# A change to a kernel

A Trainium2 kernel in Tile. Each change is traced through the code before it is run; then its result is given, and at the end why.

## The inputs

From the reference program:

~~~python
D_MODEL = 1024
BATCH = 1
SEQ = 512
DEPTH = 2
GRID_W = 64
CTX_LEN = 256
SSD_HEADS = 16
SSD_HEAD_DIM = 64
SSD_INNER = SSD_HEADS * SSD_HEAD_DIM
SSD_GROUPS = 2
SSD_STATE = 128
SSD_CONV = 5
SSD_CHUNK = 128
SSD_XBC = SSD_INNER + 2 * SSD_GROUPS * SSD_STATE
HG_HEADS = 8
HG_DK = 128
HG_DV = D_MODEL // HG_HEADS
HG_INNER_K = HG_HEADS * HG_DK
HG_INNER_V = HG_HEADS * HG_DV
HG_CHUNK = 64
IN_SIZES = (SSD_INNER, SSD_XBC, 2 * SSD_HEADS, HG_INNER_K, 2 * HG_INNER_K, HG_INNER_V, HG_INNER_V)
IN_TOTAL = sum(IN_SIZES)
MIX_OUT = SSD_INNER + HG_INNER_V
CONF_KERNEL = 31
D_FF = 2816
FFN_CONV = 3
N_EVEN = (DEPTH + 1) // 2
N_ODD = DEPTH // 2
ALPHA = (2 * DEPTH) ** 0.25
BETA = (8 * DEPTH) ** -0.25
EPS = 1e-5
F32 = jnp.float32
kernel_name = 'hybrid_ssd_hgrn2_conformer_dit_trunk'
_first_inputs = setup_inputs
_narrow_inputs = setup_inputs
~~~

The reference program's inputs, by name, type and shape:

~~~text
x: float32 [1, 512, 1024]
c: float32 [1, 1024]
ctx: float32 [1, 256, 1024]
c_ctx: float32 [1024]
ada_w: float32 [2, 1024, 6144]
ada_b: float32 [2, 6144]
post_ln_g: float32 [2, 2, 1024]
post_ln_b: float32 [2, 2, 1024]
mix_w_in: float32 [1, 1024, 7712]
ssd_conv_w: float32 [1, 5, 1536]
ssd_conv_b: float32 [1, 1536]
ssd_dt_bias: float32 [1, 2, 16]
ssd_a_log: float32 [1, 2, 16]
ssd_d: float32 [1, 16]
ssd_norm_w: float32 [1, 1024]
hg_lb_raw: float32 [1, 1024]
hg_norm_w: float32 [1, 1024]
mix_w_out: float32 [1, 2048, 1024]
conf_w1: float32 [1, 1024, 2048]
conf_b1: float32 [1, 2048]
conf_dw_w: float32 [1, 31, 1024]
conf_dw_b: float32 [1, 1024]
conf_ln_g: float32 [1, 1024]
conf_ln_b: float32 [1, 1024]
conf_w2: float32 [1, 1024, 1024]
conf_b2: float32 [1, 1024]
ffn_w_up: float32 [2, 1024, 5632]
ffn_conv_w: float32 [2, 3, 3, 2816]
ffn_conv_b: float32 [2, 2816]
ffn_w_down: float32 [2, 2816, 1024]
~~~

## The kernel

This version passes the check below. Parts that the changes do not touch are left out, as marked.

~~~python
from contextlib import ExitStack, nullcontext
import numpy as np
import concourse.bass as bass
import concourse.tile as tile
from concourse import mybir
F32 = mybir.dt.float32
F32R = mybir.dt.float32r
BF16 = mybir.dt.bfloat16
I32 = mybir.dt.int32
AF = mybir.ActivationFunctionType
ALU = mybir.AluOpType
AX = mybir.AxisListType
PSUM = bass.MemoryType.PSUM
P = 128
D = 1024
KT = D // P
T = 512
TC = 256
NCH = T // P
NCC = TC // P
H = 16
HD = 64
GH = 8
DFF = 2816
FT = DFF // P
DEPTH = 2
GW = 64
GR = T // GW
ALPHA = (2 * DEPTH) ** 0.25
EPS = 1e-5
KC = 31
C_Z = 0
C_XS = 1024
C_B = 2048
C_C = 2304
C_DT = 2560
C_Q = 2592
C_F = 3616
C_V = 5664
C_G = 6688
GRP = 3
HALVES = ((0, T // 2), (T // 2, T))
def weight_blocks():
    order = []
    def fm(w, col, kt=KT):
        order.extend((w, k * P, col) for k in range(kt))
    def tm(w, col, n, kt=KT):
        order.extend((w, k * P, col + j * P) for k in range(kt) for j in range(n))
    for k in range(KT):
        order.extend(("win", k * P, c) for c in (C_C, C_C + P, C_B, C_B + P, C_Q, C_Q + P))
    for i in range(3):
        tm("win", C_Z + i * 2 * P, 2)
    for i in range(2):
        fm("win", C_B + i * P)
    for g in range(2):
        for i in range(4):
            fm("win", C_XS + (g * 4 + i) * P)
        if g == 0:
            for i in range(3, 4):
                tm("win", C_Z + i * 2 * P, 2)
    for hp in range(4):
        tm("win", C_V + hp * 2 * P, 2)
        for h in (2 * hp, 2 * hp + 1):
            if h >= 2:
                fm("win", C_Q + h * P)
            fm("win", C_F + h * P)
            fm("win", C_F + (8 + h) * P)
    for half in range(2):
        tm("win", C_G + half * 512, 4)
    order.extend(("wout", k * P, i * P) for k in range(16) for i in range(5))
    for i in range(5, KT):
        fm("wout", i * P, 16)
    def pairs(w, second, n):
        cols = [c for i in range(n) for c in (second + i * P, i * P)]
        order.extend((w, k * P, c) for k in range(KT) for c in cols[:GRP])
        for c in cols[GRP:]:
            fm(w, c)
    def ffn(layer):
        pairs(f"up{layer}", DFF, FT)
        for i in range(KT):
            fm(f"dn{layer}", i * P, FT)
    ffn(0)
    pairs("cw1", D, KT)
    order.extend(("cw2", k * P, i * P) for k in range(KT) for i in range(5))
    for i in range(5, KT):
        fm("cw2", i * P)
    ffn(1)
    return order
ORDER = weight_blocks()
WB = 8
NWT = (len(ORDER) + WB - 1) // WB
PCOL = {}
def _cols():
    n = 0
    for name, cnt in (
        ("adab", DEPTH * 6 * 8), ("plg", 32), ("plb", 32), ("xcw", 60), ("xcb", 12), ("snw", 8), ("hnw", 8),
        ("cb1", 16), ("cdw", KC * 8), ("cdb", 8), ("clg", 8), ("clb", 8), ("cb2", 8),
        ("fcw", DEPTH * 9 * FT), ("fcb", DEPTH * FT),
    ):
        PCOL[name] = n
        n += cnt
    return n
NPC = _cols()
R_C, R_CC, R_DTB, R_AL, R_D = 0, 1024, 2048, 2080, 2112
NROW = 2128
def ap(t, off, dims):
    a = t[:]
    return bass.AP(tensor=a.tensor, offset=a.offset + off, ap=[list(a.ap[0])] + [list(d) for d in dims])
class Stop(Exception):
    pass
class Net:
    def __init__(self, tc, A, O, dbg=None, upto=None):
        self.tc, self.nc, self.A, self.O = tc, tc.nc, A, O
        self.dbg, self.upto = dbg or {}, upto
        self.es = ExitStack()
        self.stacks = []
        self.wpos = 0
        self.wtiles = []
        self.after = None
    def stack(self):
        s = ExitStack()
        self.stacks.append(s)
        return s
    def pool(self, name, bufs=1, space=None, side=None):
        kw = {"space": space} if space is not None else {}
        if side:
            kw["side"] = side
        return self.tc.tile_pool(name=name, bufs=bufs, reuse_waits="tile", **kw)
    def dump(self, name, t):
        if name in self.dbg:
            self.nc.sync.dma_start(out=self.dbg[name], in_=t)
    LA = 2
    def _wload(self):
        i = len(self.wtiles)
        nc = self.nc
        raw = self.wraw.tile([P, WB * P], F32, tag="wraw", name=f"wraw{i}")
        nc.sync.dma_start(out=raw, in_=self.A["wst"][i])
        hi = self.whi.tile([P, WB * P], F32R, tag="whi", name=f"whi{i}")
        nc.scalar.copy(hi, raw)
        lo = self.wlo.tile([P, WB * P], F32R, tag="wlo", name=f"wlo{i}")
        nc.vector.tensor_tensor(out=lo, in0=raw, in1=hi.bitcast(F32), op=ALU.subtract)
        self.wtiles.append((hi, lo))
    def wblock(self, expect, n=1):
        p = self.wpos
        assert ORDER[p] == expect, (ORDER[p], expect)
        self.wpos += n
        i, j = divmod(p, WB)
        assert j + n <= WB
        self.prefetch(i + 1 + self.LA)
        hi, lo = self.wtiles[i]
        return hi[:, j * P:(j + n) * P], lo[:, j * P:(j + n) * P]
    def prefetch(self, upto=None):
        if upto is None:
            upto = -(-self.wpos // WB) + 3
        while len(self.wtiles) < min(NWT, upto):
            self._wload()
    def mm3w(self, ps, w, a, start, stop):
        mm = self.nc.tensor.matmul
        mm(ps, w[0], a[0], start=start, stop=False)
        mm(ps, w[0], a[1], start=False, stop=False)
        mm(ps, w[1], a[0], start=False, stop=stop)
    def mm3a(self, ps, a, w, start, stop):
        mm = self.nc.tensor.matmul
        mm(ps, a[0], w[0], start=start, stop=False)
        mm(ps, a[0], w[1], start=False, stop=False)
        mm(ps, a[1], w[0], start=False, stop=stop)
    def fm(self, pool, w, col, act, kt=KT, tag="mm", n=T, also=None):
        ps = pool.tile([P, n], F32, tag=tag, name="ps")
        ps2 = pool.tile([P, also[1]], F32, tag=tag, name="ps2") if also else None
        blocks = [self.wblock((w, k * P, col)) for k in range(kt)]
        for k in range(kt):
            self.mm3w(ps, blocks[k], act(k), k == 0, k == kt - 1)
        if also:
            for k in range(kt):
                self.mm3w(ps2, blocks[k], also[0](k), k == 0, k == kt - 1)
        return (ps, ps2) if also else ps
    def pc(self, name, i):
        c = PCOL[name] + i
        return self.pcol[:, c:c + 1]
    def rsqrt(self, y, v, tmp, itmp):
        ve = self.nc.vector
        ve.tensor_scalar(out=itmp, in0=v.bitcast(I32), scalar1=1, scalar2=None, op0=ALU.logical_shift_right)
        ve.tensor_scalar(out=y.bitcast(I32), in0=itmp, scalar1=-1.0, scalar2=float(0x5F3759DF), op0=ALU.mult, op1=ALU.add)
        for _ in range(3):
            ve.tensor_tensor(out=tmp, in0=y, in1=y, op=ALU.mult)
            ve.scalar_tensor_tensor(out=tmp, in0=tmp, scalar=-0.5, in1=v, op0=ALU.mult, op1=ALU.mult)
            ve.scalar_tensor_tensor(out=y, in0=tmp, scalar=1.5, in1=y, op0=ALU.add, op1=ALU.mult)
    def ada(self, layer, j, i, cond=None, out=None, raw=None):
        nc = self.nc
        n = layer * 48 + j * 8 + i
        if raw is None:
            raw = self.adap.tile([P, D], F32, tag="ada", name=f"ada{n}")
            nc.sync.dma_start(out=raw, in_=self.A["adaw"][n])
        col = self.mod[:, n:n + 1] if out is None else out
        junk = self.adap.tile([P, D], BF16, tag="junk", name="junk", bufs=2)
        nc.vector.tensor_tensor_reduce(out=junk, in0=raw, in1=self.sc if cond is None else cond, scale=1.0,
                                       scalar=self.pc("adab", n), op0=ALU.mult, op1=ALU.add, accum_out=col)
        return raw
    def ada_some(self, n):
        with self.tc.issue_after(self.after.ins) if self.after is not None else nullcontext():
            for _ in range(n):
                if self.ada_todo:
                    self.ada(*self.ada_todo.pop(0))
    def modc(self, layer, j, i=None):
        b = layer * 48 + j * 8
        return self.mod[:, b:b + 8] if i is None else self.mod[:, b + i:b + i + 1]
    def run(self):
        nc, tc, es, A = self.nc, self.tc, self.es, self.A
        with es:
            cst = es.enter_context(self.pool("cst"))
            self.cst = cst
            self.pcol = cst.tile([P, NPC], F32, name="pcol")
            self.mod = cst.tile([P, DEPTH * 48], F32, name="mod")
            self.tri = cst.tile([P, 5 * P], F32, name="tri")
            self.ident = self.tri[:, 0:P]
            self.le, self.ge, self.gt, self.lt = (self.tri[:, (1 + i) * P:(2 + i) * P] for i in range(4))
            self.ones = cst.tile([P, P], F32, name="ones")
            self.sc = cst.tile([P, D], F32, name="sc")
            self.tb2 = cst.tile([P, 8], F32, name="tb2")
# ... lines 220 to 234 left out
    def stop(self, name):
        if self.upto == name:
            raise Stop
    def modulated(self, x, s1, sh, hi, lo, tmp):
        nc = self.nc
        nc.scalar.activation(out=hi, in_=x, func=AF.Identity, bias=sh, scale=s1)
        nc.vector.tensor_scalar(out=tmp, in0=x, scalar1=s1, scalar2=sh, op0=ALU.mult, op1=ALU.add)
        nc.vector.tensor_tensor(out=lo, in0=tmp, in1=hi.bitcast(F32), op=ALU.subtract)
    def conv5(self, ps, n, ci, tmps, out=None):
        nc = self.nc
        acc = tmps.tile([P, n], F32, tag=f"cacc{n}", name="cacc")
        nc.scalar.activation(out=acc, in_=ps, func=AF.Identity, bias=self.pc("xcb", ci), scale=self.pc("xcw", 2 * 12 + ci))
        for tap in (0, 1, 3, 4):
            d = tap - 2
            t0, t1 = max(0, -d), n - max(0, d)
            nc.vector.scalar_tensor_tensor(out=acc[:, t0:t1], in0=ps[:, t0 + d:t1 + d], scalar=self.pc("xcw", tap * 12 + ci),
                                           in1=acc[:, t0:t1], op0=ALU.mult, op1=ALU.add)
        out = acc if out is None else out
        nc.scalar.activation(out=out, in_=acc, func=AF.Silu)
        return out
    def to_tokens(self, src, dst, n, mi):
        nc = self.nc
        pt = mi.tile([P, n, P], F32, tag="mi", name="pt")
        for c in range(n):
            nc.tensor.transpose(pt[:, c, :], src[:, c * P:(c + 1) * P], self.ident)
        nc.scalar.copy(dst, pt)
    def mixer(self):
# ... lines 262 to 264 left out
        hhi = h0.tile([P, KT, T], F32R, name="hhi")
        hlo = h0.tile([P, KT, T], F32R, name="hlo")
        bc = mx.enter_context(self.pool("bc"))
        y = bc.tile([P, NCH, D], F32, name="y")
        gq = self.stack()
        hc = gq.enter_context(self.pool("hc"))
        chi = hc.tile([P, KT, TC], F32R, name="chi")
        clo = hc.tile([P, KT, TC], F32R, name="clo")
        act = lambda k: (hhi[:, k, :], hlo[:, k, :])
        actc = (lambda k: (chi[:, k, :], clo[:, k, :]), TC)
        acth = lambda k, c: ((hhi[:, k, c * P:(c + 1) * P], hlo[:, k, c * P:(c + 1) * P]) if c < NCH else
                             (chi[:, k, (c - NCH) * P:(c - NCH + 1) * P], clo[:, k, (c - NCH) * P:(c - NCH + 1) * P]))
        qs = hc.tile([P, 2, T], F32, name="qs")
        rows = hc.tile([P, NROW - R_DTB], F32, name="rows")
        ss = self.stack()
        sz = ss.enter_context(self.pool("sz")).tile([P, NCH, D], F32, name="sz")
        bp = ss.enter_context(self.pool("bp"))
        bfm = bp.tile([P, 2, T], F32, name="bfm")
        cfm = bp.tile([P, 2, T], F32, name="cfm")
        btok = bp.tile([P, 2, NCH + NCC, P], F32, name="btok")
        smod = self.cst.tile([P, 24], F32, name="smod")
        modx = self.cst.tile([P, 16], F32, name="modx")
        st = self.stack()
        tmps = st.enter_context(self.pool("st", 2))
        KEEP = 4
        self.adap = st.enter_context(self.pool("adap", 2 * KEEP + 2))
        raws = {}
        with self.pool("pst", 1, PSUM) as pst, self.pool("pst2", 2, PSUM) as mi0:
            scc = tmps.tile([P, D], F32, name="scc", bufs=1)
            nc.scalar.activation(out=self.sc, in_=self.sc, func=AF.Silu)
            banks = [pst.tile([P, T], F32, name=f"b{m}") for m in range(6)]
            cols = (C_C, C_C + P, C_B, C_B + P, C_Q, C_Q + P)
            for k in range(KT):
                raws[k] = self.ada(0, 1, k), self.ada(0, 0, k)
                xk = tmps.tile([P, T], F32, tag="xk", name="xk", bufs=3)
                dma = nc.sync.dma_start(out=xk, in_=A["xT"][k])
                nc.vector.tensor_scalar_add(smod[:, k:k + 1], self.modc(0, 1, k), 1.0)
                tmp = tmps.tile([P, T], F32, tag="htmp", name="htmp")
                self.modulated(xk, smod[:, k:k + 1], self.modc(0, 0, k), hhi[:, k, :], hlo[:, k, :], tmp)
                for m in range(6):
                    self.mm3w(banks[m], self.wblock(("win", k * P, cols[m])), act(k), k == 0, k == KT - 1)
            with self.tc.issue_after(dma.ins):
                nc.sync.dma_start(out=self.pcol[:, DEPTH * 48:], in_=A["pcol"][:, DEPTH * 48:])
# ... lines 308 to 315 left out
            for k in reversed(range(KT)):
                kept = raws[k] if k >= KT - KEEP else (None, None)
                self.ada(0, 1, k, scc, modx[:, 8 + k:9 + k], kept[0])
                self.ada(0, 0, k, scc, modx[:, k:k + 1], kept[1])
                xk = tmps.tile([P, TC], F32, tag="xk", name="xk", bufs=3)
                nc.sync.dma_start(out=xk, in_=A["ctxT"][k])
                nc.vector.tensor_scalar_add(smod[:, 8 + k:9 + k], modx[:, 8 + k:9 + k], 1.0)
                tmp = tmps.tile([P, TC], F32, tag="htmp", name="htmp")
# ... lines 324 to 335 left out
        mm = psx.enter_context(self.pool("mm", 3, PSUM))
# ... lines 337 to 339 left out
        dx = self.stack()
        dts = self.dt_stage(act, actc, sp, dx.enter_context(self.pool("dtx", 1)), mm, mi, rows)
        dx.close()
        tmps = ss.enter_context(self.pool("sst", 2))
        dt, a, ef, dtot, wdec = dts
        self.dump("dt", dt)
        for g in range(2):
            ps = mm.tile([P, TC], F32, tag="mm", name="ps")
            for k in range(KT):
                self.mm3w(ps, self.wblock(("win", k * P, C_B + g * P)), actc[0](k), k == 0, k == KT - 1)
            bcf = self.conv5(ps, TC, 8 + g, tmps)
            self.to_tokens(bcf, btok[:, g, NCH:, :], NCC, mi)
        for g in range(2):
            xct = sp.tile([P, NCC, 512], F32, tag="xct", name="xct")
            for i in range(4):
                ps, ps2 = self.fm(mm, "win", C_XS + (g * 4 + i) * P, act, also=actc)
                xf = self.conv5(ps, T, g * 4 + i, tmps)
                self.to_tokens(xf, y[:, :, (g * 4 + i) * P:(g * 4 + i + 1) * P], NCH, mi)
# ... lines 358 to 368 left out
        o = ox.enter_context(self.pool("o", side="right")).tile([P, NCH, D], F32, name="o")
        gl = self.stack()
        gp = gl.enter_context(self.pool("gla", 1))
        self.msk = gp.tile([P, 7 * P], I32, name="msk")
        nc.sync.dma_start(out=self.msk, in_=A["msk"])
        gd = gl.enter_context(self.pool("gla2", 2))
        for hp in range(4):
            v = gd.tile([P, NCH + NCC, 2 * P], F32, tag="v", name="v")
            blocks = [self.wblock(("win", k * P, C_V + hp * 2 * P), 2) for k in range(KT)]
            for c in range(0, NCH + NCC, 2):
                ps = mm.tile([P, 2, 2 * P], F32, tag="mm", name="psv")
                for j in range(2):
                    for k in range(KT):
                        self.mm3a(ps[:, j, :], acth(k, c + j), blocks[k], k == 0, k == KT - 1)
                nc.scalar.copy(v[:, c:c + 2, :], ps)
            for h in (2 * hp, 2 * hp + 1):
                self.gla(h, v[:, :, (h % 2) * P:(h % 2 + 1) * P], act, actc, qs, o, gp, gd, mm, lv, mi)
        self.dump("o", o)
        gl.close()
# ... lines 388 to 391 left out
    def dt_stage(self, act, actc, sp, sx, mm, mi, rows):
        nc = self.nc
        NC6 = NCH + NCC
        wd = sx.tile([P, KT, 32], F32, name="wd")
        nc.gpsimd.dma_start(out=wd, in_=self.A["wdt"])
        wh = sx.tile([P, KT, 32], F32R, name="wh")
        wl = sx.tile([P, KT, 32], F32R, name="wl")
        nc.scalar.copy(wh, wd)
        nc.vector.tensor_tensor(out=wl, in0=wd, in1=wh.bitcast(F32), op=ALU.subtract)
        dfm = sx.tile([32, T + TC], F32, name="dfm")
        for a_, n, off in ((act, T, 0), (actc[0], TC, T)):
            ps = mm.tile([P, n], F32, tag="mm", name="ps")
            for k in range(KT):
                self.mm3w(ps[:32, :], (wh[:, k, :], wl[:, k, :]), a_(k), k == 0, k == KT - 1)
            nc.scalar.copy(dfm[:, off:off + n], ps[:32, :])
        pt = mi.tile([P, NC6, 32], F32, tag="mi", name="ptd")
        for c in range(NC6):
            nc.tensor.transpose(pt[:, c, :], dfm[:, c * P:(c + 1) * P], self.ident[:32, :32])
        x = sx.tile([P, NC6, 32], F32, name="dtx")
        nc.vector.tensor_tensor(out=x, in0=pt, in1=ap(rows, 0, [[0, NC6], [1, 32]]), op=ALU.add)
        e = sx.tile([P, NC6, 32], F32, name="dte")
        z = sx.tile([P, NC6, 32], F32, name="dtz")
        pw = sx.tile([P, NC6, 32], F32, name="dtp")
# ... lines 415 to 425 left out
        dt = sp.tile([P, NC6, 2, H], F32, name="dt")
        nc.vector.scalar_tensor_tensor(out=dt[:].rearrange("p c d h -> p c (d h)"), in0=pw, scalar=2.0, in1=x, op0=ALU.mult, op1=ALU.add)
        ea = sx.tile([P, 32], F32, name="ea")
        nc.scalar.activation(out=ea, in_=rows[:, R_AL - R_DTB:R_AL - R_DTB + 32], func=AF.Exp)
        a = sp.tile([P, NC6, 2, H], F32, name="a")
# ... lines 431 to 433 left out
        p1 = mi.tile([P, 4, NC6, H], F32, tag="mi", name="p1")
        p2 = mi.tile([P, 2, NC6, H], F32, tag="mi", name="p2")
# ... lines 436 to 440 left out
        ef = sp.tile([P, 4, NC6, H], F32, name="ef")
        dtot = sp.tile([P, 2, NC6, H], F32, name="dtot")
        nc.scalar.activation(out=ef, in_=p1, func=AF.Exp)
        nc.scalar.activation(out=dtot, in_=p2, func=AF.Exp)
        wdec = sp.tile([P, 2, NC6, H], F32, name="wdec")
# ... lines 446 to 450 left out
    def zproj(self, i, sz, acth, pool, tag):
        blocks = [self.wblock(("win", k * P, C_Z + i * 2 * P), 2) for k in range(KT)]
        for c in range(0, NCH, 2):
            ps = pool.tile([P, 2, 2 * P], F32, tag=tag, name="psz")
            for j in range(2):
                for k in range(KT):
                    self.mm3a(ps[:, j, :], acth(k, c + j), blocks[k], k == 0, k == KT - 1)
            self.nc.scalar.activation(out=sz[:, c:c + 2, i * 2 * P:(i + 1) * 2 * P], in_=ps, func=AF.Silu)
    def rstd(self, pool, ssq, n, cnt):
        v, r, t = (pool.tile([P, n], F32, tag=f"{x}{n}", name=x) for x in ("v", "r", "t"))
        it = pool.tile([P, n], I32, tag=f"i{n}", name="it")
        self.nc.vector.tensor_scalar(out=v, in0=ssq, scalar1=1.0 / cnt, scalar2=EPS, op0=ALU.mult, op1=ALU.add)
        self.rsqrt(r, v, t, it)
        return r
    def ssd(self, g, y, xct, bfm, cfm, btok, dts, rows, sz, sp, tmps, lv, mi):
        nc = self.nc
        dt, a, ef, dtot, wdec = dts
        NC6 = NCH + NCC
        ch = lambda t, d, c: t[:, d, c, g * GH:(g + 1) * GH]
        heads = lambda t: t.rearrange("p (h d) -> p h d", h=GH)
        def bch(t, n):
            return bass.AP(tensor=t.tensor, offset=t.offset, ap=[list(t.ap[0]), [1, t.shape[1]], [0, n]])
        def weigh(c, d):
            src = y[:, c, g * 512:(g + 1) * 512] if c < NCH else xct[:, c - NCH, :]
            xd = tmps.tile([P, 512], F32, tag="xd", name="xd")
            nc.vector.tensor_tensor(out=heads(xd[:]), in0=heads(src), in1=bch(ch(wdec, d, c), HD), op=ALU.mult)
            return xd
        def carry(new, old, u, d, c):
            tmp = tmps.tile([P, 512], F32, tag="ctmp", name="ctmp", bufs=1)
            nc.vector.tensor_tensor(out=heads(tmp[:]), in0=heads(old), in1=bch(ch(dtot, d, c), HD), op=ALU.mult)
            nc.vector.tensor_tensor(out=new, in0=tmp, in1=u, op=ALU.add)
        sb = sp.tile([P, NCH, 512], F32, tag="sb", name="sb")
        sf = tmps.tile([P, 512], F32, tag="sf", name="sf")
        for d, dst in ((0, sf[:]), (1, sb[:, NCH - 1, :])):
            u = mi.tile([P, 512], F32, tag="mi", name="u0")
# ... lines 486 to 489 left out
        for c in range(NCH - 1, 0, -1):
            u = mi.tile([P, 512], F32, tag="mi", name="u")
            nc.tensor.matmul(u, btok[:, g, c, :], weigh(c, 1), start=True, stop=True)
            carry(sb[:, c - 1, :], sb[:, c, :], u, 1, c)
        pcb = lv.tile([P, NCH, P], F32, tag="lv", name="pcb")
        for c in range(NCH):
            nc.tensor.matmul(pcb[:, c, :], bfm[:, g, c * P:(c + 1) * P], cfm[:, g, c * P:(c + 1) * P], start=True, stop=True)
        cbm = sp.tile([P, 2, NCH, P], F32, tag="cbm", name="cbm")
# ... lines 498 to 500 left out
        ssq = tmps.tile([P, NCH], F32, tag="ssq", name="ssq")
        for c in range(NCH):
            yp = mi.tile([P, 512], F32, tag="mi", name="yp")
            for hq in range(2):
                h0 = g * GH + hq * 4
                r = tmps.tile([P, 2, 4, P], F32, tag="r", name="r", bufs=1)
                seg = lv.tile([P, 4, P], F32, tag="lv", name="seg")
# ... lines 508 to 512 left out
                e = tmps.tile([P, 4, P], F32, tag="e", name="e")
                nc.scalar.activation(out=e, in_=seg, func=AF.Exp)
                w = tmps.tile([P, 4, P], F32, tag="w", name="w")
# ... lines 516 to 520 left out
                for j in range(4):
                    hh = hq * 4 + j
                    nc.tensor.matmul(yp[:, hh * HD:(hh + 1) * HD], e[:, j, :], y[:, c, (g * GH + hh) * HD:(g * GH + hh + 1) * HD], start=True, stop=True)
            xd = weigh(c, 0) if c < NCH - 1 else None
            offs = []
            for d in range(2):
                po = mi.tile([P, 512], F32, tag="mi", name="po")
                nc.tensor.matmul(po, cfm[:, g, c * P:(c + 1) * P], sf if d == 0 else sb[:, c, :], start=True, stop=True)
                t = tmps.tile([P, 512], F32, tag="yo", name="yo")
# ... lines 530 to 539 left out
            if xd is not None:
                u = mi.tile([P, 512], F32, tag="mi", name="u")
                nc.tensor.matmul(u, btok[:, g, c, :], xd, start=True, stop=True)
                sf2 = tmps.tile([P, 512], F32, tag="sf", name="sf")
# ... lines 544 to 549 left out
    def gla(self, h, v, act, actc, qs, o, gp, gd, mm, lv, mi):
        nc = self.nc
        TT = nc.vector.tensor_tensor
        f = gd.tile([P, 2, T], F32, tag="f", name="f")
        kq = gd.tile([P, 4, T], F32, tag="kq", name="kq")
        fc = gd.tile([P, 2, TC], F32, tag="fc", name="fc", bufs=1)
        kc = gd.tile([P, 2, TC], F32, tag="kc", name="kc", bufs=1)
        q = qs[:, h % 2, :]
        if h >= 2:
            ps = self.fm(mm, "win", C_Q + h * P, act)
            nc.scalar.activation(out=q, in_=ps, func=AF.Silu)
        for d in range(2):
            ps, ps2 = self.fm(mm, "win", C_F + (8 * d + h) * P, act, also=actc)
            nc.scalar.activation(out=f[:, d, :], in_=ps, func=AF.Sigmoid)
            nc.scalar.activation(out=kq[:, d, :], in_=ps, func=AF.Sigmoid, scale=-1.0)
# ... lines 565 to 567 left out
        while m < TC:
# ... lines 569 to 571 left out
            if n > 2:
                t2 = gp.tile([P, 2, n // 2], F32, tag=f"tc{n}", name="tc")
# ... lines 574 to 577 left out
        s = gp.tile([P, 2, NCH, P], F32, tag="s", name="s")
        pk = mi.tile([P, 2 * NCC, P], F32, tag="mi", name="pk")
# ... lines 580 to 582 left out
        kt = gp.tile([P, 2 * NCC, P], F32, tag="kt", name="ktc", bufs=2)
        nc.scalar.copy(kt, pk)
        pu = mi.tile([P, 2, P], F32, tag="mi", name="pu")
        for d in range(2):
            for c in range(NCC):
                nc.tensor.matmul(pu[:, d, :], kt[:, d * NCC + c, :], v[:, NCH + c, :], start=c == 0, stop=c == NCC - 1)
            nc.scalar.copy(s[:, d, 0 if d == 0 else NCH - 1, :], pu[:, d, :])
        p = gd.tile([P, NCH, P], F32, tag="p", name="p")
        kd = gp.tile([P, T], F32, tag="kg", name="kd", bufs=2)
        TT(out=kd, in0=kq[:, 0, :], in1=kq[:, 1, :], op=ALU.add)
        ps = lv.tile([P, NCH, P], F32, tag="lv", name="lev")
# ... lines 594 to 599 left out
        while m < P:
            nb = T // (2 * m)
            kg = gp.tile([P, T], F32, tag="kg", name="kg", bufs=2)
            nc.scalar.copy(ap(kg, 0, [[2 * m, nb], [m, 2], [1, m]]), ap(kq, 0, [[2 * m, nb], [T + m, 2], [1, m]]))
            ps = lv.tile([P, NCH, P], F32, tag="lv", name="lev")
# ... lines 605 to 614 left out
            t2 = gp.tile([P, 2, n // 2], F32, tag=f"t{n}", name="t")
            TT(out=t2, in0=t[:, :, 0::2], in1=t[:, :, 1::2], op=ALU.mult)
            t, n, m, lev = t2, n // 2, m * 2, lev + 1
        for d in range(2):
            cs = list(range(NCH - 1)) if d == 0 else list(range(NCH - 1, 0, -1))
            pk = mi.tile([P, NCH, P], F32, tag="mi", name="pk")
            kt = gp.tile([P, NCH, P], F32, tag="kt", name="kt", bufs=2)
            for c in cs:
                nc.tensor.transpose(pk[:, c, :], kq[:, d, c * P:(c + 1) * P], self.ident)
            lo = min(cs)
            nc.scalar.copy(kt[:, lo:lo + NCH - 1, :], pk[:, lo:lo + NCH - 1, :])
            pu = mi.tile([P, NCH, P], F32, tag="mi", name="pu")
            for c in cs:
                nc.tensor.matmul(pu[:, c, :], kt[:, c, :], v[:, c, :], start=True, stop=True)
            for c in cs:
                nc.vector.scalar_tensor_tensor(out=s[:, d, c + 1 if d == 0 else c - 1, :], in0=s[:, d, c, :], scalar=t[:, d, c:c + 1],
                                               in1=pu[:, c, :], op0=ALU.mult, op1=ALU.add)
        po = mi.tile([P, NCH, P], F32, tag="mi", name="po")
# ... lines 633 to 638 left out
    def merge(self, mx, ox, y, o, acth):
        nc = self.nc
        TT = nc.vector.tensor_tensor
        op = self.stack()
        mp = op.enter_context(self.pool("mop"))
        ohi = mp.tile([P, 16, T], F32R, name="ohi")
        olo = mp.tile([P, 16, T], F32R, name="olo")
# ... lines 646 to 648 left out
        mm = ps_.enter_context(self.pool("mm", 5, PSUM))
        mi = ps_.enter_context(self.pool("mi", 3, PSUM))
        def proj(base, half):
            bk = [mm.tile([P, 512], F32, tag="mm", name="psz") for _ in range(NCH)]
            for k in range(KT):
                w = self.wblock(("win", k * P, base + half * 512), 4)
                for c in range(NCH):
                    self.mm3a(bk[c], acth(k, c), w, k == 0, k == KT - 1)
            return bk
        def emit(src, wname, half, off):
            for i in range(4):
                pt = mi.tile([P, NCH, P], F32, tag="mi", name="pt")
                for c in range(NCH):
                    nc.tensor.transpose(pt[:, c, :], src[:, c, half * 512 + i * P:half * 512 + (i + 1) * P], self.ident)
                col = self.pc(wname, half * 4 + i)
                n = off + half * 4 + i
                nc.scalar.activation(out=ohi[:, n, :], in_=pt[:].rearrange("p c t -> p (c t)"), func=AF.Identity, scale=col)
                nc.vector.scalar_tensor_tensor(out=olo[:, n, :], in0=pt[:].rearrange("p c t -> p (c t)"), scalar=col,
                                               in1=ohi[:, n, :].bitcast(F32), op0=ALU.mult, op1=ALU.subtract)
        for half in range(2):
            emit(y, "snw", half, 0)
        so = tm.tile([P, NCH * 8], F32, tag="so", name="so")
        for c in range(NCH):
            for half in range(2):
                sq = tm.tile([P, 512], F32, tag="sg", name="sq")
# ... lines 674 to 676 left out
        for half in range(2):
            self.ada_some(4)
            bk = proj(C_G, half)
            for c in range(NCH):
                oc = o[:, c, half * 512:(half + 1) * 512]
                oh = oc.rearrange("p (h d) -> p h d", h=4)
                TT(out=oh, in0=oh, in1=ap(r, c * 8 + half * 4, [[1, 4], [0, P]]), op=ALU.mult)
                sg = tm.tile([P, 512], F32, tag="sg", name="sg")
                nc.scalar.activation(out=sg, in_=bk[c], func=AF.Silu)
                TT(out=oc, in0=oc, in1=sg, op=ALU.mult)
            emit(o, "hnw", half, 8)
        self.dump("mo", ohi.bitcast(F32))
        ps_.close()
        self.stop("merge")
        ox.close()
        es = self.es
        self.x = es.enter_context(self.pool("x", side="right")).tile([P, KT, T], F32, name="x")
        self.work = es.enter_context(self.pool("work", 4, side="right"))
        self.mm = es.enter_context(self.pool("mm", 5, PSUM))
        self.lnps = es.enter_context(self.pool("lnps", 1, PSUM))
        for k in range(KT):
            nc.sync.dma_start(out=self.x[:, k, :], in_=self.A["xT"][k])
            nc.scalar.mul(self.x[:, k, :], self.x[:, k, :], ALPHA)
        ln = self.ln_start()
        bk = [self.mm.tile([P, T], F32, tag="mm", name="psg") for _ in range(5)]
        for k in range(16):
            for i in range(5):
                self.mm3w(bk[i], self.wblock(("wout", k * P, i * P)), (ohi[:, k, :], olo[:, k, :]), k == 0, k == 15)
        self.ada_some(99)
        for i in range(5):
            self.ln_add(ln, i, self.residual(bk[i], 0, 2, i))
        self.project(ln, "wout", lambda k: (ohi[:, k, :], olo[:, k, :]), 16, 0, 2, 1, first=5)
        assert not self.ada_todo
        op.close()
        mx.close()
        self.adap = es.enter_context(self.pool("adap", 2, side="right"))
        self.ada_todo = [(0, 5, i) for i in range(8)] + [(1, j, i) for j in (2, 1, 0, 4, 3, 5) for i in range(8)]
        self.post(ln, 0, 0)
    def project(self, ln, w, act, kt, layer, j, tail, then=None, first=0):
        for i in range(first, KT - tail):
            ps = self.fm(self.mm, w, i * P, act, kt=kt)
            self.ln_add(ln, i, self.residual(ps, layer, j, i))
            if then:
                then(i)
        last = range(KT - tail, KT)
        blocks = {i: [self.wblock((w, k * P, i * P)) for k in range(kt)] for i in last}
        ln.append([])
        for t0, t1 in HALVES:
            for i in last:
                ps = self.mm.tile([P, t1 - t0], F32, tag="mm", name="psh")
                for k in range(kt):
                    self.mm3w(ps, blocks[i][k], [a[:, t0:t1] for a in act(k)], k == 0, k == kt - 1)
                self.ln_add(ln, i, self.residual(ps, layer, j, i, t0, t1), t0, t1)
            ln[3].append(self.ln_stats(ln, t0, t1))
    def residual(self, ps, layer, j, i, t0=0, t1=T):
        r = self.x[:, i, t0:t1]
        self.nc.vector.scalar_tensor_tensor(out=r, in0=ps, scalar=self.modc(layer, j, i), in1=r, op0=ALU.mult, op1=ALU.add)
        return self.x[:, i, :]
    def ln_start(self):
        a1 = self.work.tile([P, T], F32, tag="a1", name="a1", bufs=1)
        a2 = self.work.tile([P, T], F32, tag="a2", name="a2", bufs=1)
        return [a1, a2, {}]
    def ln_add(self, ln, i, r, t0=0, t1=T):
        nc = self.nc
        a1, a2, rs = ln[:3]
        first = i == 0
        if t0 == 0:
            rs[i] = r
        r = r[:, t0:t1]
        if first:
            nc.scalar.activation(out=a2[:, t0:t1], in_=r, func=AF.Square)
            return
        sq = self.work.tile([P, t1 - t0], F32, tag="t", name="sq")
        nc.scalar.activation(out=sq, in_=r, func=AF.Square)
        nc.vector.tensor_tensor(out=a1[:, t0:t1], in0=(rs[0] if i == 1 else a1)[:, t0:t1], in1=r, op=ALU.add)
        nc.vector.tensor_tensor(out=a2[:, t0:t1], in0=a2[:, t0:t1], in1=sq, op=ALU.add)
    def ln_stats(self, ln, t0, t1):
        nc = self.nc
        a1, a2, rs = ln[:3]
        n = (t1 - t0) // P
        sm = self.lnps.tile([P, 2 * n], F32, tag="sm", name="sm")
        for j, a in enumerate((a1, a2)):
            for c in range(n):
                nc.tensor.matmul(sm[:, j * n + c:j * n + c + 1], a[:, t0 + c * P:t0 + (c + 1) * P], self.ones[:, 0:1], start=True, stop=True)
        sw = lambda name, w, dt=F32: self.work.tile([P, w], dt, tag=f"{name}{w}", name=name, bufs=2)
        st, v, r, tmp, it = sw("st", 2 * n), sw("v", n), sw("rs", n), sw("vt", n), sw("vi", n, I32)
        nc.vector.tensor_scalar_mul(st, sm, 1.0 / D)
        mu = st[:, 0:n]
        nc.vector.tensor_tensor(out=tmp, in0=mu, in1=mu, op=ALU.mult)
        nc.vector.scalar_tensor_tensor(out=v, in0=st[:, n:], scalar=EPS, in1=tmp, op0=ALU.add, op1=ALU.subtract)
        pb = self.lnps.tile([P, 2, t1 - t0], F32, tag="pb", name="pb", bufs=2 if n < NCH else 1)
        for c in range(n):
            nc.tensor.transpose(pb[:, 0, c * P:(c + 1) * P], ap(st, c, [[0, P]]), self.ident)
        self.rsqrt(r, v, tmp, it)
        for c in range(n):
            nc.tensor.transpose(pb[:, 1, c * P:(c + 1) * P], ap(r, c, [[0, P]]), self.ident)
        return pb
    def ln_normed(self, ln, pb, i, t0, t1, pool):
        n = pool.tile([P, t1 - t0], F32, tag="t", name="n")
        self.nc.vector.tensor_tensor(out=n, in0=ln[2][i][:, t0:t1], in1=pb[:, 0, :], op=ALU.subtract)
        self.nc.vector.tensor_tensor(out=n, in0=n, in1=pb[:, 1, :], op=ALU.mult)
        return n
    def group(self, w, cols):
        pss = [self.mm.tile([P, T], F32, tag="mm", name="psg") for _ in cols]
        blocks = [[self.wblock((w, k * P, c)) for c in cols] for k in range(KT)]
        for t0, t1 in HALVES:
            for k in range(KT):
                a = [x[:, t0:t1] for x in self.act(k)]
                for ps, b in zip(pss, blocks[k]):
                    self.mm3w(ps[:, t0:t1], b, a, k == 0, k == KT - 1)
        return pss
    def split(self, x, hi, lo):
        nc = self.nc
        nc.scalar.copy(hi, x)
        nc.vector.tensor_tensor(out=lo, in0=x, in1=hi.bitcast(F32), op=ALU.subtract)
    def post(self, ln, layer, which):
        nc = self.nc
        V = nc.vector
        b = (layer * 2 + which) * 8
        pg, pb = (self.pcol[:, PCOL[n] + b:PCOL[n] + b + 8] for n in ("plg", "plb"))
        last = layer == DEPTH - 1 and which == 1
        if not last:
            nl = layer + which
            sh, sc = (self.modc(nl, j) for j in ((3, 4) if which == 0 else (0, 1)))
            cg, cb, ag, ab = (self.work.tile([P, 8], F32, tag=n, name=n, bufs=1) for n in ("cg", "cb", "ag", "ab"))
            V.scalar_tensor_tensor(out=cg, in0=sc, scalar=1.0, in1=pg, op0=ALU.add, op1=ALU.mult)
            V.scalar_tensor_tensor(out=cb, in0=sc, scalar=1.0, in1=pb, op0=ALU.add, op1=ALU.mult)
            V.tensor_tensor(out=cb, in0=cb, in1=sh, op=ALU.add)
            V.tensor_scalar_mul(ag, pg, ALPHA)
            V.tensor_scalar_mul(ab, pb, ALPHA)
            if which == 1:
                V.tensor_tensor(out=self.tb2, in0=self.pcol[:, PCOL["cb2"]:PCOL["cb2"] + 8], in1=self.modc(nl, 2), op=ALU.mult)
                V.tensor_tensor(out=ab, in0=ab, in1=self.tb2, op=ALU.add)
            self.hx = self.stack()
            hp = self.hx.enter_context(self.pool("h1"))
            hhi = hp.tile([P, KT, T], F32R, name="h1hi")
            hlo = hp.tile([P, KT, T], F32R, name="h1lo")
            self.act = lambda k: (hhi[:, k, :], hlo[:, k, :])
        self.prefetch()
        if last:
            op = self.es.enter_context(self.pool("out", 8))
        for (t0, t1), p in zip(HALVES, ln[3]):
            for i in range(KT):
                if last:
                    n = self.ln_normed(ln, p, i, t0, t1, op)
                    nc.scalar.activation(out=n, in_=n, func=AF.Identity, scale=pg[:, i:i + 1], bias=pb[:, i:i + 1])
                    nc.sync.dma_start(out=self.O["out"][i][:, t0:t1], in_=n)
                    continue
                d = self.x[:, i, t0:t1]
                V.tensor_tensor(out=d, in0=d, in1=p[:, 0, :], op=ALU.subtract)
                n = self.work.tile([P, t1 - t0], F32, tag="t", name="n")
                V.scalar_tensor_tensor(out=n, in0=d, scalar=cg[:, i:i + 1], in1=p[:, 1, :], op0=ALU.mult, op1=ALU.mult)
                h = hhi[:, i, t0:t1]
                nc.scalar.activation(out=h, in_=n, func=AF.Identity, bias=cb[:, i:i + 1])
                self.after = V.scalar_tensor_tensor(out=hlo[:, i, t0:t1], in0=n, scalar=cb[:, i:i + 1], in1=h.bitcast(F32),
                                                    op0=ALU.add, op1=ALU.subtract)
        if not last:
            self.rest = (ln[3], ag, ab)
        self.dump(f"x{layer}{which}", self.x)
    def next_x(self, n):
        nc = self.nc
        pbs, ag, ab = self.rest
        for i in range(n * KT // 4, (n + 1) * KT // 4):
            for (t0, t1), p in zip(HALVES, pbs):
                d = self.x[:, i, t0:t1]
                nc.vector.scalar_tensor_tensor(out=d, in0=d, scalar=ag[:, i:i + 1], in1=p[:, 1, :], op0=ALU.mult, op1=ALU.mult)
            nc.scalar.activation(out=self.x[:, i, :], in_=self.x[:, i, :], func=AF.Identity, bias=ab[:, i:i + 1])
    def ffn(self, layer):
        nc = self.nc
        fx = self.stack()
        gp = fx.enter_context(self.pool("g"))
        ghi = gp.tile([P, FT, T], F32R, name="ghi")
        glo = gp.tile([P, FT, T], F32R, name="glo")
        grid = lambda t: t[:].rearrange("p (r c) -> p r c", r=GR)
        cols = [c for i in range(FT) for c in (DFF + i * P, i * P)]
        ready = self.group(f"up{layer}", cols[:GRP])
        nxt = lambda c: ready.pop(0) if ready else self.fm(self.mm, f"up{layer}", c, self.act)
        for i in range(FT):
            pg = nxt(DFF + i * P)
            pv = nxt(i * P)
            acc = self.work.tile([P, T], F32, tag="t", name="acc")
            wcol = lambda dy, dx: self.pc("fcw", (layer * 9 + dy * 3 + dx) * FT + i)
            nc.scalar.activation(out=acc, in_=pg, func=AF.Identity, scale=wcol(1, 1), bias=self.pc("fcb", layer * FT + i))
            for dy in range(3):
                for dx in range(3):
                    if dy == dx == 1:
                        continue
                    r0, r1 = max(0, 1 - dy), GR - max(0, dy - 1)
                    c0, c1 = max(0, 1 - dx), GW - max(0, dx - 1)
                    o = grid(acc)[:, r0:r1, c0:c1]
                    nc.vector.scalar_tensor_tensor(out=o, in0=grid(pg)[:, r0 + dy - 1:r1 + dy - 1, c0 + dx - 1:c1 + dx - 1],
                                                   scalar=wcol(dy, dx), in1=o, op0=ALU.mult, op1=ALU.add)
            nc.scalar.activation(out=acc, in_=acc, func=AF.Gelu)
            nc.vector.tensor_tensor(out=acc, in0=acc, in1=pv, op=ALU.mult)
            self.split(acc, ghi[:, i, :], glo[:, i, :])
            if 1 <= i <= 4:
                self.next_x(i - 1)
            self.ada_some(1 if i % 3 else 2)
        ln = self.ln_start()
        self.project(ln, f"dn{layer}", lambda k: (ghi[:, k, :], glo[:, k, :]), FT, layer, 5, 1, lambda i: self.ada_some(4))
        fx.close()
        self.hx.close()
        self.post(ln, layer, 1)
        self.stop(f"ffn{layer}")
    def conformer(self):
        nc = self.nc
        PAD = 16
        cx = self.stack()
        cp = cx.enter_context(self.pool("cf"))
        ct = cx.enter_context(self.pool("cft", 2))
        cdw = self.pcol[:, PCOL["cdw"]:PCOL["cdw"] + KC * 8]
        whi = cp.tile([P, KC * 8], F32R, name="cwhi")
        wlo = cp.tile([P, KC * 8], F32R, name="cwlo")
        self.split(cdw, whi, wlo)
        cr = cp.tile([P, KT, T], F32, name="cr")
        ln = self.ln_start()
        cols = [c for i in range(KT) for c in (D + i * P, i * P)]
        ready = self.group("cw1", cols[:GRP])
        nxt = lambda c: ready.pop(0) if ready else self.fm(self.mm, "cw1", c, self.act)
        for ip in range(0, KT, 2):
            us = []
            for i in (ip, ip + 1):
                pg = nxt(D + i * P)
                pa = nxt(i * P)
                sg = self.work.tile([P, T], F32, tag="t", name="sg")
                nc.scalar.activation(out=sg, in_=pg, func=AF.Sigmoid, bias=self.pc("cb1", 8 + i))
                u = ct.tile([P, T], F32, tag="u", name="u", bufs=4)
                nc.vector.scalar_tensor_tensor(out=u, in0=pa, scalar=self.pc("cb1", i), in1=sg, op0=ALU.add, op1=ALU.mult)
                uhi = ct.tile([P, T + 2 * PAD], F32R, tag="uhi", name="uhi", bufs=4)
                ulo = ct.tile([P, T + 2 * PAD], F32R, tag="ulo", name="ulo", bufs=4)
# ... lines 907 to 915 left out
            for i, (u, uhi, ulo) in zip((ip, ip + 1), us):
                nc.scalar.activation(out=cr[:, i, :], in_=u, func=AF.Identity, scale=self.pc("cdw", mid * 8 + i), bias=self.pc("cdb", i))
                pc = self.mm.tile([P, T], F32, tag="mm", name="pc")
                for n, tap in enumerate(pet):
                    d = tap - mid
                    wc = slice(tap * 8 + i, tap * 8 + i + 1)
                    dhi = ct.tile([P, P], F32R, tag="dhi", name="dhi", bufs=4)
                    dlo = ct.tile([P, P], F32R, tag="dlo", name="dlo", bufs=4)
                    nc.scalar.mul(dhi, self.ident, whi[:, wc].bitcast(F32))
                    nc.scalar.mul(dlo, self.ident, wlo[:, wc].bitcast(F32))
                    s = slice(PAD + d, PAD + d + T)
                    self.mm3w(pc, (dhi, dlo), (uhi[:, s], ulo[:, s]), n == 0, n == len(pet) - 1)
                pcs.append(pc)
            for tap in range(KC):
# ... lines 930 to 934 left out
                    acc = cr[:, i, :]
                    nc.vector.scalar_tensor_tensor(out=acc[:, t0:t1], in0=u[:, t0 + d:t1 + d], scalar=self.pc("cdw", tap * 8 + i),
                                                   in1=acc[:, t0:t1], op0=ALU.mult, op1=ALU.add)
            for pc, i in zip(pcs, (ip, ip + 1)):
                nc.vector.tensor_tensor(out=cr[:, i, :], in0=cr[:, i, :], in1=pc, op=ALU.add)
            for i in (ip, ip + 1):
                self.ln_add(ln, i, cr[:, i, :])
        shi = cp.tile([P, KT, T], F32R, name="shi")
        slo = cp.tile([P, KT, T], F32R, name="slo")
        pbs = [self.ln_stats(ln, t0, t1) for t0, t1 in HALVES]
        self.prefetch()
        bk = [self.mm.tile([P, T], F32, tag="mm", name="psg") for _ in range(5)]
        for k in range(KT):
            for (t0, t1), p in zip(HALVES, pbs):
                n = self.ln_normed(ln, p, k, t0, t1, self.work)
                nc.scalar.activation(out=n, in_=n, func=AF.Silu, scale=self.pc("clg", k), bias=self.pc("clb", k))
                self.split(n, shi[:, k, t0:t1], slo[:, k, t0:t1])
            for i in range(5):
                self.mm3w(bk[i], self.wblock(("cw2", k * P, i * P)), (shi[:, k, :], slo[:, k, :]), k == 0, k == KT - 1)
        ln = self.ln_start()
        for i in range(5):
            self.ln_add(ln, i, self.residual(bk[i], 1, 2, i))
        self.project(ln, "cw2", lambda k: (shi[:, k, :], slo[:, k, :]), KT, 1, 2, 2, first=5)
        cx.close()
        self.hx.close()
        self.post(ln, 1, 0)
        self.stop("conf")
    PE_TAPS = tuple(tuple(t for t in range(n) if t != KC // 2) for n in (10, 10, 12, 17))
def build(tc, A, O, dbg=None, upto=None):
    Net(tc, A, O, dbg, upto).run()
def layout(inp):
    f = {k: np.asarray(v) for k, v in inp.items()}
    mats = {"win": f["mix_w_in"][0], "wout": f["mix_w_out"][0], "cw1": f["conf_w1"][0], "cw2": f["conf_w2"][0]}
    for l in range(DEPTH):
        mats[f"up{l}"] = f["ffn_w_up"][l]
        mats[f"dn{l}"] = f["ffn_w_down"][l]
    wst = np.zeros((NWT, P, WB * P), np.float32)
    for n, (w, r, c) in enumerate(ORDER):
        i, j = divmod(n, WB)
        wst[i, :, j * P:(j + 1) * P] = mats[w][r:r + P, c:c + P]
    out = {"wst": wst}
    out["adaw"] = np.ascontiguousarray(f["ada_w"].transpose(0, 2, 1)).reshape(DEPTH * 48, P, D)
    out["xT"] = np.ascontiguousarray(f["x"][0].T).reshape(KT, P, T)
    out["ctxT"] = np.ascontiguousarray(f["ctx"][0].T).reshape(KT, P, TC)
    out["wdt"] = np.ascontiguousarray(mats["win"][:, C_DT:C_DT + 32].reshape(KT, P, 32).transpose(1, 0, 2))
    col = lambda v: v.reshape(-1, P).T
    parts = [
        col(f["ada_b"]), col(f["post_ln_g"]), col(f["post_ln_b"]), col(f["ssd_conv_w"][0]), col(f["ssd_conv_b"][0]),
        col(f["ssd_norm_w"][0]), col(f["hg_norm_w"][0]), col(f["conf_b1"][0]), col(f["conf_dw_w"][0]), col(f["conf_dw_b"][0]),
# ... lines 984 to 986 left out
    assert out["pcol"].shape == (P, NPC)
    out["rows"] = np.concatenate([f["c"][0], f["c_ctx"], f["ssd_dt_bias"][0].ravel(), f["ssd_a_log"][0].ravel(), f["ssd_d"][0]])[None]
    s, t = np.arange(P)[:, None], np.arange(P)[None, :]
    out["tri"] = np.concatenate([(s == t), (s <= t), (s >= t), (s > t), (s < t)], 1).astype(np.float32)
    out["msk"] = np.concatenate([((s // m) ^ (t // m)) == 1 for m in (1, 2, 4, 8, 16, 32, 64)], 1).astype(np.int32)
    return out
def kernel(**inputs):
    import concourse.bacc as bacc
    from concourse.bass_utils import run_bass_kernel_spmd
    arrays = layout(inputs)
    nc = bacc.Bacc("TRN2", target_bir_lowering=False, num_devices=1)
    A = {k: nc.dram_tensor(k, v.shape, mybir.dt.from_np(v.dtype), kind="ExternalInput").ap() for k, v in arrays.items()}
    O = {"out": nc.dram_tensor("out", (KT, P, T), F32, kind="ExternalOutput").ap()}
    with tile.TileContext(nc) as tc:
        build(tc, A, O)
    res = run_bass_kernel_spmd(nc, [arrays], core_ids=[0])
    out = np.asarray(res.results[0]["out"])
    return np.ascontiguousarray(out.reshape(D, T).T)[None]
~~~

## The check

Each version is built for the chip and then run in the instruction-level simulator with its race detector on. The run must end, and the outputs must be finite and agree with the reference within bounds. A version can fail by a data race, a semaphore race, a deadlock, NaN or inf, wrong values, a read of memory that it has not written, or a refusal by the build. The simulator fills memory that was never written with NaN and refuses most reads of bytes that still belong to an earlier tile. Tile gives a tile its slot at its first write; tiles of one tag take their slots in the order in which the code first writes them, while other ready work may be reordered; a deadlock over slots is found when the kernel is built.

## Change 1, to the kernel above

~~~diff
--- before.py
+++ after.py
@@ -39,6 +39,9 @@
 C_V = 5664
 C_G = 6688
 GRP = 3
+NW1, NC1 = 5, 5
+TAIL_W, TAIL_D, TAIL_C = 3, 2, 3
+WB = 8
 HALVES = ((0, T // 2), (T // 2, T))
 def weight_blocks():
     order = []
@@ -67,27 +70,30 @@
             fm("win", C_F + (8 + h) * P)
     for half in range(2):
         tm("win", C_G + half * 512, 4)
-    order.extend(("wout", k * P, i * P) for k in range(16) for i in range(5))
-    for i in range(5, KT):
-        fm("wout", i * P, 16)
+    order.extend(("wout", k * P, i * P) for k in range(16) for i in range(NW1))
+    def rest(w, first, tail, kt):
+        for i in range(first, KT - tail):
+            fm(w, i * P, kt)
+        for _ in HALVES:
+            for i in range(KT - tail, KT):
+                fm(w, i * P, kt)
+    rest("wout", NW1, TAIL_W, 16)
     def pairs(w, second, n):
         cols = [c for i in range(n) for c in (second + i * P, i * P)]
+        order.extend([None] * (-len(order) % WB))
         order.extend((w, k * P, c) for k in range(KT) for c in cols[:GRP])
         for c in cols[GRP:]:
             fm(w, c)
     def ffn(layer):
         pairs(f"up{layer}", DFF, FT)
-        for i in range(KT):
-            fm(f"dn{layer}", i * P, FT)
+        rest(f"dn{layer}", 0, TAIL_D, FT)
     ffn(0)
     pairs("cw1", D, KT)
-    order.extend(("cw2", k * P, i * P) for k in range(KT) for i in range(5))
-    for i in range(5, KT):
-        fm("cw2", i * P)
+    order.extend(("cw2", k * P, i * P) for k in range(KT) for i in range(NC1))
+    rest("cw2", NC1, TAIL_C, KT)
     ffn(1)
     return order
 ORDER = weight_blocks()
-WB = 8
 NWT = (len(ORDER) + WB - 1) // WB
 PCOL = {}
 def _cols():
@@ -141,6 +147,8 @@
         nc.vector.tensor_tensor(out=lo, in0=raw, in1=hi.bitcast(F32), op=ALU.subtract)
         self.wtiles.append((hi, lo))
     def wblock(self, expect, n=1):
+        while ORDER[self.wpos] is None:
+            self.wpos += 1
         p = self.wpos
         assert ORDER[p] == expect, (ORDER[p], expect)
         self.wpos += n
@@ -698,14 +706,14 @@
             nc.sync.dma_start(out=self.x[:, k, :], in_=self.A["xT"][k])
             nc.scalar.mul(self.x[:, k, :], self.x[:, k, :], ALPHA)
         ln = self.ln_start()
-        bk = [self.mm.tile([P, T], F32, tag="mm", name="psg") for _ in range(5)]
+        bk = [self.mm.tile([P, T], F32, tag="mm", name="psg") for _ in range(NW1)]
         for k in range(16):
-            for i in range(5):
+            for i in range(NW1):
                 self.mm3w(bk[i], self.wblock(("wout", k * P, i * P)), (ohi[:, k, :], olo[:, k, :]), k == 0, k == 15)
         self.ada_some(99)
-        for i in range(5):
+        for i in range(NW1):
             self.ln_add(ln, i, self.residual(bk[i], 0, 2, i))
-        self.project(ln, "wout", lambda k: (ohi[:, k, :], olo[:, k, :]), 16, 0, 2, 1, first=5)
+        self.project(ln, "wout", lambda k: (ohi[:, k, :], olo[:, k, :]), 16, 0, 2, TAIL_W, first=NW1)
         assert not self.ada_todo
         op.close()
         mx.close()
@@ -719,13 +727,12 @@
             if then:
                 then(i)
         last = range(KT - tail, KT)
-        blocks = {i: [self.wblock((w, k * P, i * P)) for k in range(kt)] for i in last}
         ln.append([])
         for t0, t1 in HALVES:
             for i in last:
                 ps = self.mm.tile([P, t1 - t0], F32, tag="mm", name="psh")
                 for k in range(kt):
-                    self.mm3w(ps, blocks[i][k], [a[:, t0:t1] for a in act(k)], k == 0, k == kt - 1)
+                    self.mm3w(ps, self.wblock((w, k * P, i * P)), [a[:, t0:t1] for a in act(k)], k == 0, k == kt - 1)
                 self.ln_add(ln, i, self.residual(ps, layer, j, i, t0, t1), t0, t1)
             ln[3].append(self.ln_stats(ln, t0, t1))
     def residual(self, ps, layer, j, i, t0=0, t1=T):
@@ -873,7 +880,7 @@
                 self.next_x(i - 1)
             self.ada_some(1 if i % 3 else 2)
         ln = self.ln_start()
-        self.project(ln, f"dn{layer}", lambda k: (ghi[:, k, :], glo[:, k, :]), FT, layer, 5, 1, lambda i: self.ada_some(4))
+        self.project(ln, f"dn{layer}", lambda k: (ghi[:, k, :], glo[:, k, :]), FT, layer, 5, TAIL_D, lambda i: self.ada_some(5))
         fx.close()
         self.hx.close()
         self.post(ln, layer, 1)
@@ -943,18 +950,18 @@
         slo = cp.tile([P, KT, T], F32R, name="slo")
         pbs = [self.ln_stats(ln, t0, t1) for t0, t1 in HALVES]
         self.prefetch()
-        bk = [self.mm.tile([P, T], F32, tag="mm", name="psg") for _ in range(5)]
+        bk = [self.mm.tile([P, T], F32, tag="mm", name="psg") for _ in range(NC1)]
         for k in range(KT):
             for (t0, t1), p in zip(HALVES, pbs):
                 n = self.ln_normed(ln, p, k, t0, t1, self.work)
                 nc.scalar.activation(out=n, in_=n, func=AF.Silu, scale=self.pc("clg", k), bias=self.pc("clb", k))
                 self.split(n, shi[:, k, t0:t1], slo[:, k, t0:t1])
-            for i in range(5):
+            for i in range(NC1):
                 self.mm3w(bk[i], self.wblock(("cw2", k * P, i * P)), (shi[:, k, :], slo[:, k, :]), k == 0, k == KT - 1)
         ln = self.ln_start()
-        for i in range(5):
+        for i in range(NC1):
             self.ln_add(ln, i, self.residual(bk[i], 1, 2, i))
-        self.project(ln, "cw2", lambda k: (shi[:, k, :], slo[:, k, :]), KT, 1, 2, 2, first=5)
+        self.project(ln, "cw2", lambda k: (shi[:, k, :], slo[:, k, :]), KT, 1, 2, TAIL_C, first=NC1)
         cx.close()
         self.hx.close()
         self.post(ln, 1, 0)
@@ -969,7 +976,7 @@
         mats[f"up{l}"] = f["ffn_w_up"][l]
         mats[f"dn{l}"] = f["ffn_w_down"][l]
     wst = np.zeros((NWT, P, WB * P), np.float32)
-    for n, (w, r, c) in enumerate(ORDER):
+    for n, (w, r, c) in ((n, b) for n, b in enumerate(ORDER) if b):
         i, j = divmod(n, WB)
         wst[i, :, j * P:(j + 1) * P] = mats[w][r:r + P, c:c + P]
     out = {"wst": wst}
~~~

### Trace

1. The diff, hunk by hunk:
- New constants `NW1, NC1 = 5, 5`, `TAIL_W, TAIL_D, TAIL_C = 3, 2, 3`. `WB = 8` moves above `weight_blocks`.
- `weight_blocks`: a helper `rest` lists tail columns once per half, `pairs` pads with `None` to a multiple of `WB`, and the old `WB` line goes.
- `wblock`: skips `None` entries, moving `self.wpos`.
- `merge`: 5 becomes `NW1`, and the tail goes from 1 to 3 (tag "mm", `a1`, `a2`, `x`).
- `project`: the `blocks` dictionary is removed. Each half asks `wblock` again (tags "whi", "wlo", "wraw", "mm").
- `ffn`: tail 1 to 2, `ada_some(4)` to `ada_some(5)`.
- `conformer`: 5 becomes `NC1`, tail 2 to 3.
- `layout`: skips `None` when filling `wst`.

2. Are the names defined when `ORDER = weight_blocks()` runs? `WB`, `HALVES` and the constants all stand above the function. The inner `rest` is a local function and does not touch `self.rest`. `len(order)` inside `pairs` is taken when the extend is evaluated, so the pad is computed on the current list.

3. Do the consumers meet ORDER in the listed order? wout: `merge` takes k 0..15 by i 0..4, which is 80 blocks. In `project`, `range(5, 8 - 3)` is empty, and `rest` has the same empty range. Then half 0 takes i = 5, 6, 7 with k 0..15, and half 1 repeats it: 96 blocks. `rest` emits `for _ in HALVES: for i in range(5, 8): fm(w, i * P, 16)`, the same nesting. cw2: 40 blocks, then an empty range, then 2 x 3 x 8 = 48. dn: i = 0..5 by `self.fm` (132 blocks), then for each half i = 6, 7 with 22 each, 88 in all, total 220. The `assert ORDER[p] == expect` would catch a slip at build time, and none appears.

4. Where do pads fall? The printed win list is made of multiples of 8: 48, 16 per `tm(...,2)`, 8 per `fm`, 32 per `tm(...,4)`. wout is 176. So `pairs("up0")` pads 0. up is 24 + 41*8 = 352. dn0 is 220, and 220 mod 8 = 4, so cw1 gets 4 pads. cw1 is 128 and cw2 88, so up1 gets 0. dn1 ends the list at offset 4 of its last tile, and NWT rounds up.

5. Can a multi-block request cross a tile or hit a pad? `assert j + n <= WB` concerns only win requests of 2 and 4, whose positions did not move. At cw1 the first `wblock` steps over four `None`s and lands at j = 0. The while loop reads `ORDER[self.wpos]` only when a block is requested, and the list ends in a real block, so no index runs past the end.

6. `prefetch()` in `post` after dn0: wpos stands at offset 4 of tile a-1, and `-(-wpos // 8) + 3` is a + 3, so tiles a, a+1, a+2 are loaded. These are the 24 blocks of `group("cw1")`. The last streaming request had already loaded up to index a+1, so one tile is added. The count agrees with the aligned case before the change.

7. Could weight slots now deadlock? The depths of the weight pools stand in lines of `run` left out, so demands are compared. `group` takes 24 aligned blocks, 3 tiles plus 2 of lookahead, before and after. `fm` with kt = 22 in dn starts at offsets 0, 6, 4, 2, 0, 6 for i = 0..5. Offset 6 spans 28/8, four tiles, with two ahead. The old code had the same start offsets 0, 6, 4, 2, 0, 6, 4 and then 2. The maximum is unchanged.
The tail previously held 22, 16 or 2x8 blocks over both halves. It now uses each block directly after its request, so a tile is needed only until the PE passes it. In the tail a load of tile i+3 waits on the copy, the subtract and the matmuls that use an earlier tile, and none of these comes behind work that needs tile i+3, so no cycle forms.

8. Stale weights between halves? The second half refetches the same matrix blocks from new positions of `wst`. `layout` enumerates ORDER, so position n is filled from `mats[w][r:r+P, c:c+P]` for repeats too. In `((n, b) for n, b in enumerate(ORDER) if b)` n stays the true index, so pads leave zeros and do not shift blocks. `wst` and the DRAM tensor both take their shape from NWT. `hi` and `lo` are made for each tile as before.

9. PSUM: tag "mm" has 5 slots, "sm" 1, "pb" 2 for n = 2: eight banks. In the wout tail the five `bk` tiles are read by `residual` before the "psh" tiles, emitted after. "psh" number 1 takes the slot of `bk[0]` once its residual has read it. That residual needs `self.modc(0, 2, i)`, written by the two `self.ada_some(4)` calls of `merge`, emitted before it. The half-1 tiles 4, 5, 6 cycle through slots whose residuals precede them, so nothing waits on a later item.
Each "psh" chain begins with start at k == 0 and ends at kt - 1 in its own bank. Per the PSUM page of the Trainium skill, a first_mm clears has_written over its whole bank and written quadrants. Two live tiles never share a bank here, so no other open chain is hit.

10. LayerNorm sums with a longer tail: for i = 5, half 0 adds `r[:, 0:256]` to `a1`, `a2`; half 1 adds columns 256:512. Does any tail index hit the i == 0 or i == 1 branches of `ln_add`? The smallest tail index is 5 for wout and cw2, 6 for dn, so no. `rs[i]` is set at t0 == 0 and holds the full row of `self.x`. `ln_stats(0, 256)` is emitted after i = 7 of half 0, when all eight rows have been added there. Full-width rows 0..4 (0..5 in dn) cover both halves. Each half sums eight rows exactly once.
`residual` updates `x[:, i, t0:t1]` once per half, with no double add from the repeated weights.

11. "pb" lifetimes: a new pair is written at the project tail. Earlier `pb` readers in `next_x` run at i = 1..4 of the up loop, before the dn tail. In `conformer` the `pbs` readers are in the k loop before `project`; where `next_x` runs there is in left-out lines, and its position relative to the tail does not move.

12. Modulation counts: `ada_todo` has 56 items. The up0 loop calls 22 + 8 = 30, leaving 26. The old dn0 did 7 x 4 = 28, and the new does 6 x 5 = 30, so all are emitted by i = 5 and an empty list is guarded by `if self.ada_todo`. `modc(0, 5, i)` is among the first 8. `post(ln, 0, 1)` reads layer 1 j = 0, 1, 2, done. Layer 1 j = 3, 4, 5 is done too. Had the multiplier stayed 4, 24 < 26 would have left two columns; the change to 5 removes that.

13. Operand legality: weights are F32R slices [128,128] as stationary, activations F32R [128,256] halves, the shape the old tail used. SBUF does not grow. No engine change occurs.

14. Weighing: the riskiest new access is the half-1 refetch across tiles in dn0, followed by the four pads before cw1. It is closed by `rest` nesting matching `project`, the skip in `wblock`, and the indexed fill in `layout`. Weight slot demand peaks where it did before. The unseen lines of `run` and `conformer` are the residual doubt. The forecast is that the version passes.

Verdict before the run: it passes the check (chance of passing: 93 in 100).

### Result

The version passed the check.

## Why change 1 passed

A near version deadlocked:

~~~text
DeadlockException: Deadlock detected!
Tile whi158_10361 (needed by I-10362, InstTensorCopy from kernel.py::144) is waiting for a slot of tag 'whi' of pool 'whi' (bufs=3); all of that tag's slots are held by whi155_10231, whi156_10261, whi157_10291.
Tile uhi_11283 (needed by I-11285, InstMemset from kernel.py::912) is waiting for a slot of tag 'uhi' (without tag= or offset=, a tile's tag is its name) of pool 'cft' (bufs=4); all of that tag's slots are held by uhi_10621, uhi_10664, uhi_10935, uhi_11009.
[cut]
~~~

From that version to this one:

~~~diff
--- before.py
+++ after.py
@@ -42,4 +42,5 @@
 NW1, NC1 = 5, 5
 TAIL_W, TAIL_D, TAIL_C = 3, 2, 3
+WB = 8
 HALVES = ((0, T // 2), (T // 2, T))
 def weight_blocks():
@@ -80,4 +81,5 @@
     def pairs(w, second, n):
         cols = [c for i in range(n) for c in (second + i * P, i * P)]
+        order.extend([None] * (-len(order) % WB))
         order.extend((w, k * P, c) for k in range(KT) for c in cols[:GRP])
         for c in cols[GRP:]:
@@ -93,5 +95,4 @@
     return order
 ORDER = weight_blocks()
-WB = 8
 NWT = (len(ORDER) + WB - 1) // WB
 PCOL = {}
@@ -147,4 +148,6 @@
         self.wtiles.append((hi, lo))
     def wblock(self, expect, n=1):
+        while ORDER[self.wpos] is None:
+            self.wpos += 1
         p = self.wpos
         assert ORDER[p] == expect, (ORDER[p], expect)
@@ -974,5 +977,5 @@
         mats[f"dn{l}"] = f["ffn_w_down"][l]
     wst = np.zeros((NWT, P, WB * P), np.float32)
-    for n, (w, r, c) in enumerate(ORDER):
+    for n, (w, r, c) in ((n, b) for n, b in enumerate(ORDER) if b):
         i, j = divmod(n, WB)
         wst[i, :, j * P:(j + 1) * P] = mats[w][r:r + P, c:c + P]
~~~

The delicate place is `group("cw1")`. It requests 24 blocks, then runs `for t0, t1 in HALVES` outside `for k in range(KT)`, so its first weight tile is read again after its last has been read. Every tile it spans must be live together, and the message gives tag `whi` three slots.

By count, win, wout and up0 hold 496 + 176 + 352 = 1024 blocks, and dn0 now holds 220. The list stands at 1244, offset 4 of tile 155. Unpadded, the 24 blocks span tiles 155 to 158. The message shows exactly this: `whi158` waits while whi155, whi156 and whi157 hold all slots. The first half needs 158; the slot of 155 is released only after the second half has read it. The `uhi` wait is likely a consequence, since its users come behind the stuck matmuls.

`order.extend([None] * (-len(order) % WB))` adds four entries, so the group starts at 1248 and fills tiles 156 to 158. The skip in `wblock` and the indexed fill in `layout` keep request and data aligned. The parent's dn0 had 176 blocks and stayed aligned without padding. The deciding rule, that a slot is freed only after its tile's last reader, comes from the code and the message.

On a chip. No chip run of this version is shown, and a pass in the simulator leaves that open.

The trace in hindsight. The forecast was right. Steps 4 and 6 decided it: four pads before cw1, and 24 blocks in three tiles. Step 7 used that but compared tiles spanned, setting `fm`'s "four tiles" beside the group's three. Spanning four is harmless in the dn calls of `fm`, which pass no `also`, walk k once and release each tile; it is fatal in `group`, which rereads from the start. The step never said this, and step 14 named the dn0 refetch as the main risk instead. Recounted and correct: 352, 220, 128 and 88 blocks, and 30 + 26 = 56 modulation items. Step 7 worked without the pool depth, in left-out lines; step 11 left the place of `next_x` in `conformer` open. The pass settles both for this version.

To carry over. When a change alters how many blocks a streamed weight list holds, recompute the start offset of every later consumer that rereads its blocks from the start, and compare the tiles it spans with the slots of the tag. A consumer that walks its blocks once may span more tiles than there are slots.
